# A change to a kernel

A Trainium2 kernel in Tile. Each change is traced through the code before it is run; then its result is given, and at the end why.

## The inputs

From the reference program:

~~~python
D_MODEL = 1024
BATCH = 1
SEQ = 1024
DEPTH = 2
HEAD_DIM = 64
N_A_LAYERS = DEPTH // 2
N_B_LAYERS = DEPTH - N_A_LAYERS
MAIN_W = (3 * D_MODEL) // 4
DIFF_HEADS = MAIN_W // (2 * HEAD_DIM)
DIFF_W = DIFF_HEADS * 2 * HEAD_DIM
SB_HEADS = MAIN_W // HEAD_DIM
SB_W = SB_HEADS * HEAD_DIM
MEM_HEADS = 4
MEM_LEN = 256
MEM_W = D_MODEL - MAIN_W
MEM_HEAD_DIM = MEM_W // MEM_HEADS
MIX_W = DIFF_W + MEM_W
A_IN = 3 * DIFF_W + MEM_W + MIX_W
B_IN = SB_W + MEM_W + MIX_W
ROPE_DIM = HEAD_DIM // 4
ROPE_THETA = 500000.0
BLOCK = 128
EPS = 1e-6
kernel_name = "yoco_diffattn_stickbreak_memory_hybrid"
_drawn_inputs = setup_inputs
def setup_inputs(seed: int = 0) -> dict:
    key = jax.random.key(seed)
    ks = jax.random.split(key, 24)
    nrm = lambda k, shape: jax.random.normal(k, shape, jnp.float32)
    gain = lambda k, shape: 1.0 + 0.02 * nrm(k, shape)
    s_in = D_MODEL ** -0.5
    return {
        "x": nrm(ks[0], (BATCH, SEQ, D_MODEL)),
        "mem": nrm(ks[1], (BATCH, MEM_LEN, D_MODEL)),
        "positions": jnp.broadcast_to(jnp.arange(SEQ, dtype=jnp.int32), (BATCH, SEQ)),
        "a_norm": gain(ks[2], (N_A_LAYERS, D_MODEL)),
        "a_w_in": nrm(ks[3], (N_A_LAYERS, D_MODEL, A_IN)) * s_in,
        "a_q_norm": gain(ks[4], (N_A_LAYERS, HEAD_DIM)),
        "a_k_norm": gain(ks[5], (N_A_LAYERS, HEAD_DIM)),
        "a_lambda_q1": 0.1 * nrm(ks[6], (N_A_LAYERS, HEAD_DIM)),
        "a_lambda_k1": 0.1 * nrm(ks[7], (N_A_LAYERS, HEAD_DIM)),
        "a_lambda_q2": 0.1 * nrm(ks[8], (N_A_LAYERS, HEAD_DIM)),
        "a_lambda_k2": 0.1 * nrm(ks[9], (N_A_LAYERS, HEAD_DIM)),
        "a_subln": gain(ks[10], (N_A_LAYERS, 2 * HEAD_DIM)),
        "a_w_out": nrm(ks[11], (N_A_LAYERS, MIX_W, D_MODEL)) * (MIX_W ** -0.5),
        "kv_norm": gain(ks[12], (D_MODEL,)),
        "w_kv_shared": nrm(ks[13], (D_MODEL, 2 * SB_W)) * s_in,
        "b_norm": gain(ks[14], (N_B_LAYERS, D_MODEL)),
        "b_w_in": nrm(ks[15], (N_B_LAYERS, D_MODEL, B_IN)) * s_in,
        "b_w_out": nrm(ks[16], (N_B_LAYERS, MIX_W, D_MODEL)) * (MIX_W ** -0.5),
        "mem_norm": gain(ks[17], (DEPTH, D_MODEL)),
        "mem_w_kv": nrm(ks[18], (DEPTH, D_MODEL, 2 * MEM_W)) * s_in,
        "mem_q_norm": gain(ks[19], (DEPTH, MEM_HEAD_DIM)),
        "mem_k_norm": gain(ks[20], (DEPTH, MEM_HEAD_DIM)),
    }
def setup_inputs(seed=0):
    import zlib
    import numpy as np
    out = dict(_drawn_inputs(seed))
    spreads = {}
    factors = {'a_norm': 3.328,
     'a_q_norm': 7.348,
     'a_k_norm': 6.316,
     'a_lambda_q1': 5.236,
     'a_lambda_k2': 8.0,
     'a_subln': 6.139,
     'kv_norm': 8.0,
     'b_norm': 8.0,
     'mem_norm': 8.0,
     'mem_q_norm': 8.0,
     'mem_k_norm': 8.0}
    for name, (base, spread) in spreads.items():
        noise = np.random.default_rng([zlib.crc32(name.encode()), seed]).standard_normal(out[name].shape)
        drawn = base * np.exp(spread * noise) if base else spread * noise
        out[name] = __import__('jax').numpy.asarray(drawn.astype(out[name].dtype))
    for name, factor in factors.items():
        out[name] = (out[name] * factor).astype(out[name].dtype)
    return out
~~~

## The kernel

This version passes the check below. Parts that the changes do not touch are left out, as marked.

~~~python
from contextlib import ExitStack
import concourse.bass as bass
import concourse.tile as tile
from concourse import mybir
from concourse._compat import with_exitstack
from concourse.masks import make_identity
F32 = mybir.dt.float32
F32R = mybir.dt.float32r
BF16 = mybir.dt.bfloat16
AF = mybir.ActivationFunctionType
ALU = mybir.AluOpType
AX = mybir.AxisListType
PSUM = bass.MemoryType.PSUM
EPS = 1e-6
LAMBDA_INIT = 0.2
NEG = -1e30
HP = 150
NH = 6
TWO_PI = 6.283185307179586476925286766559
GA, GKV, GB, GM, GS = 0, 8, 16, 24, 40
def _parts(value, bits, n):
    import math
    out = []
    for _ in range(n):
        m, e = math.frexp(value)
        q = math.ldexp(math.floor(m * 2 ** bits), e - bits)
        out.append(q)
        value -= q
        if value <= 0.0:
            break
    return out
@with_exitstack
def trunk(ctx: ExitStack, tc: tile.TileContext, xT, memT, pos, gains, vecs, wA, wAm, wAg, wAo,
          wB, wBm, wBg, wBo, wM, invf, out):
    nc = tc.nc
    P = 128
    V, S, G, T = nc.vector, nc.scalar, nc.gpsimd, nc.tensor
    cst = ctx.enter_context(tc.tile_pool(name="cst", bufs=1))
    hp = ctx.enter_context(tc.tile_pool(name="hp", bufs=2))
    wp = ctx.enter_context(tc.tile_pool(name="wp", bufs=11))
    rawp = ctx.enter_context(tc.tile_pool(name="rawp", bufs=4))
    kp = ctx.enter_context(tc.tile_pool(name="kp", bufs=3))
    vp = ctx.enter_context(tc.tile_pool(name="vp", bufs=3))
    qp = ctx.enter_context(tc.tile_pool(name="qp", bufs=4))
    ep = ctx.enter_context(tc.tile_pool(name="ep", bufs=4))
    wtp = ctx.enter_context(tc.tile_pool(name="wtp", bufs=2))
    wk = ctx.enter_context(tc.tile_pool(name="wk", bufs=2))
    sm = ctx.enter_context(tc.tile_pool(name="sm", bufs=4))
    slp = ctx.enter_context(tc.tile_pool(name="slp", bufs=5))
    drp = ctx.enter_context(tc.tile_pool(name="drp", bufs=1, space=bass.MemoryType.DRAM))
    psc = ctx.enter_context(tc.tile_pool(name="psc", bufs=3, space=PSUM))
    ppj = ctx.enter_context(tc.tile_pool(name="ppj", bufs=2, space=PSUM))
    ptr = ctx.enter_context(tc.tile_pool(name="ptr", bufs=3, space=PSUM))
    y_dr = [drp.tile([2, 8, P, 512], F32, name=f"y_dr{l}") for l in range(2)]
    kv_dr = drp.tile([P, 2, 512], F32, name="kv_dr")
    x1_dr = drp.tile([2, P, 8, 512], F32, name="x1_dr")
    ident0 = ep.tile([P, P], F32, name="ident0", tag="e")
    make_identity(nc, ident0)
    identR = cst.tile([P, P], F32R, name="identR")
    V.tensor_copy(identR, ident0)
    identF = identR.bitcast(F32)
    maskA = cst.tile([P, 512], BF16, name="maskA")
# ... lines 63 to 65 left out
    onesD = cst.tile([P, 1], F32, name="onesD")
    V.memset(onesD, 1.0 / 1024.0)
    onesV = cst.tile([P, 1], F32, name="onesV")
    V.memset(onesV, 1.0 / 128.0)
    mhalf = cst.tile([P, 8], F32, name="mhalf")
    V.memset(mhalf, -0.5)
    warm = cst.tile([P, 1], F32, name="warm")
    S.activation(warm, mhalf[:, :1], AF.Sin)
    gn = cst.tile([P, 41], F32, name="gn")
    nc.scalar.dma_start(gn, gains)
    vb = cst.tile([P, 6, 64], F32, name="vb")
    pos_i = cst.tile([P, 8], mybir.dt.int32, name="pos_i")
    def tt(eng, out_, a, b, op):
        eng.tensor_tensor(out_, a, b, op)
    def urgent(off=HP):
        return tc.high_priority(offset=off)
    def rsqrt_pool(t, n):
        with urgent():
            G.tensor_tensor(t, t, mhalf[:, :n], ALU.pow)
    def load_w(src, n, gcols=(), way="pool", raw=None):
        if raw is None:
            raw = rawp.tile([P, 384], F32, name="raw", tag="raw")
            nc.sync.dma_start(raw[:, :n], src)
        w = wp.tile([P, 2, 384], F32R, name="w", tag="w")
# ... lines 90 to 103 left out
    def load_packed(src, gbase=None, way="pool"):
        ws = []
        flat = src.rearrange("p k m -> p (k m)")
        for i, k0 in enumerate((0, 3, 6)):
            n = min(3, 8 - k0)
            gc = ()
            if gbase is not None:
                gc = [(j * P, (j + 1) * P, gn[:, gbase + k0 + j:gbase + k0 + j + 1]) for j in range(n)]
            ws.append(load_w(flat[:, k0 * P:(k0 + n) * P], n * P, gc, way))
        return lambda part, kt: ws[kt // 3][:, part, (kt % 3) * P:(kt % 3 + 1) * P]
    r_t = [cst.tile([P, 8], F32, name=f"r_t{l}") for l in range(2)]
    er_t = [cst.tile([P, 8], F32, name=f"er_t{l}") for l in range(2)]
    rb = cst.tile([P, 1024], F32, name="rb")
    def squares(a, x, k, eng=None):
        t = a[:, 1 if k else 0, :]
        S.activation(t, x, AF.Square)
        if k:
            tt(eng or V, a[:, 0, :], a[:, 0, :], t, ALU.add)
    def load_x(src, c, gbase, l, hs, parts, st=None):
        st = {} if st is None else st
        def piece(k0, m, pool):
            if k0 == 0:
                hs[c] = hp.tile([P, 2, 8, 512], F32R, name="h", tag="h")
                if l == 0:
                    st["a"] = kp.tile([P, 2, 512], F32, name="accs", tag="k")
            h = hs[c]
            xs = pool.tile([P, m, 512], F32, name="xs", tag="wT" if pool is wtp else "e")
# ... lines 131 to 144 left out
        def norms():
            ms = ptr.tile([P, 512], F32, name="ms", tag="tr")
            for b in range(4):
                T.matmul(ms[:, b:b + 1], st["a"][:, 0, b * P:(b + 1) * P], onesD, start=True, stop=True)
            V.tensor_scalar(r, ms[:, :4], EPS, None, ALU.add)
            V.tensor_scalar(er_t[l][:, 4 * c:4 * c + 4], r, EPS, None, ALU.mult)
            rsqrt_pool(r, 4)
        def rows():
            t = ptr.tile([P, 512], F32, name="rows", tag="tr")
            for b in range(4):
                T.matmul(t[:, b * P:(b + 1) * P], r[:, b:b + 1].broadcast_to([P, P]), identF,
                         start=True, stop=True)
            S.copy(rb[:, c * 512:(c + 1) * 512], t)
# ... lines 158 to 160 left out
    rope = cst.tile([P, 2, 8, 2, 16], F32, name="rope", tag="tab")
    cg, sg = rope[:, 0], rope[:, 1]
    keep = {}
    def stick_mask():
        m = keep["m"] = cst.tile([P, 1024], BF16, name="stick", tag="tab")
        G.memset(m, 0.0)
        G.affine_select(out=m[:, 896:], in_=m[:, 896:], pattern=[[-1, P]], compare_op=ALU.is_gt, fill=1.0,
                        base=0, channel_multiplier=1)
    def rope_tables():
        tab = vp.tile([P, 12, 64], F32, name="tab", tag="v")
# ... lines 171 to 179 left out
        MAGIC = 12582912.0
# ... lines 181 to 209 left out
    nlam = cst.tile([P, 1], F32, name="nlam")
    def lambdas():
        lv = ep.tile([P, 6, 64], F32, name="lv", tag="e")
        nc.scalar.dma_start(lv[:, 0:4, :], vecs[6:10].partition_broadcast(P))
        t = lv[:, 4:6, :]
        d = sm.tile([P, 2], F32, name="ld", tag="ld", bufs=1)
        for i in range(2):
            tt(V, t[:, i, :], lv[:, 2 * i, :], lv[:, 2 * i + 1, :], ALU.mult)
        V.tensor_reduce(d, t, AX.X, ALU.add)
        S.activation(d, d, AF.Exp)
        tt(V, nlam, d[:, 1:2], d[:, 0:1], ALU.subtract)
        V.tensor_scalar(nlam, nlam, LAMBDA_INIT, None, ALU.subtract)
    def new_nat():
        return wk.tile([P, 4, 4, 64], F32R, name="nat", tag="nat", bufs=3)
    for t_ in [new_nat() for _ in range(3)]:
        G.memset(t_.bitcast(F32), 0.0)
    def head_sums(ps):
        sq = wk.tile([P, 256], F32, name="sq", tag="sq")
        S.activation(sq, ps[:, :256], AF.Square, scale=0.125)
        ss = sm.tile([P, 4], F32, name="ss", tag="ss")
        V.tensor_reduce(ss, sq.rearrange("p (g d) -> p g d", d=64), AX.X, ALU.add)
        return ss
    def head_rs(ps, er, ss=None):
        ss = head_sums(ps) if ss is None else ss
        V.tensor_scalar(ss, ss, er, None, ALU.add)
        rsqrt_pool(ss, 4)
        return ss
    def split4(A3, scale=None, eng=None):
        nat = new_nat()
        hi, lo = nat[:, :, 0:2, :], nat[:, :, 2, :]
        twice = A3.unsqueeze(2).broadcast_to([P, 4, 2, 64])
        one = nat[:, :, 1, :].bitcast(F32)
        if scale is None:
            S.copy(hi, twice)
            tt(eng or G, lo, A3, one, ALU.subtract)
        else:
            S.activation(hi, twice, AF.Copy, scale=scale)
            V.scalar_tensor_tensor(lo, A3, scale, one, ALU.mult, ALU.subtract)
        return nat
    def turn_q(nat, g):
        bank = ptr.tile([P, 512], F32, name="tb", tag="tr")
        for i in range(4):
            T.transpose(bank.bitcast(F32R)[:, i * P:(i + 1) * P],
                        nat[:, g + i // 2, 2 * (i % 2):2 * (i % 2) + 2, :], identR)
        q = qp.tile([P, 4, P], F32R, name="q", tag="q")
        with urgent():
            S.copy(q, bank.rearrange("p (g t) -> p g t", g=4))
        return q
    def turn_k(nat, g):
        bank = ptr.tile([P, 512], F32, name="ta", tag="tr")
        for i in range(2):
            T.transpose(bank.bitcast(F32R)[:, i * P:(i + 1) * P], nat[:, g + i, 1:3, :], identR)
        return bank[:, :256].rearrange("p (g t) -> p g t", g=2)
    C512, C384, C256 = 648, 489, 327
    def mixed(main, fill):
        r = []
        tm, tf = sum(c for c, _ in main) or 1, sum(c for c, _ in fill) or 1
        i = j = 0
        dm = df = 0.0
        while i < len(main) or j < len(fill):
            if j >= len(fill) or (i < len(main) and dm / tm <= df / tf):
                r.append(main[i])
                i, dm = i + 1, dm + main[i][0]
            else:
                r.append(fill[j])
                j, df = j + 1, df + fill[j][0]
        return r
    def merge(main, fill):
        for _, f in mixed(main, fill):
            f()
    def mm3(o, a, b, first, last):
        T.matmul(o, a[0], b[0], start=first, stop=False)
        T.matmul(o, a[0], b[1], start=False, stop=False)
        T.matmul(o, a[1], b[0], start=False, stop=last)
    def P_chunks(u, b, hs):
        st = {}
        def go(kt):
            if kt == 0:
                st["ps"] = ppj.tile([P, 512], F32, name="pq", tag="pj")
            h, tok, w = hs[b // 4], slice((b % 4) * P, (b % 4 + 1) * P), u.ws[kt]
            mm3(st["ps"][:, :u.n], (h[:, 0, kt, tok], h[:, 1, kt, tok]), (w[:, 0, :u.n], w[:, 1, :u.n]),
                kt == 0, kt == 7)
            if kt == 7:
                u.evac(b, st["ps"])
        c = C384 if u.n == 384 else C256
        return [(c, lambda kt=kt: go(kt)) for kt in range(8)]
    def first_P(u, hs):
        st = []
        def go(kt):
            if kt == 0:
                st.extend(psc.tile([P, 512], F32, name="pq0", tag="sc") for _ in range(3))
                st.append(ptr.tile([P, 512], F32, name="pq0", tag="tr"))
            for b in range(4):
                h, tok, w = hs[0], slice(b * P, (b + 1) * P), u.ws[kt]
                mm3(st[b][:, :u.n], (h[:, 0, kt, tok], h[:, 1, kt, tok]), (w[:, 0, :u.n], w[:, 1, :u.n]),
                    kt == 0, kt == 7)
        def ev(b):
            u.evac(b, st[b], ss[b])
        ss = {}
        def sums(b):
            ss[b] = head_sums(st[b])
# ... lines 311 to 313 left out
    def gate_chunks(l, t, wf, hs, c, split=False):
        st = {}
        def go(kt):
            if kt == 0:
                st["ps"] = ppj.tile([P, 512], F32, name="pg", tag="pj")
            f, h, ps = wf[t], hs[c], st["ps"]
            mm3(ps, (f(0, kt), f(1, kt)), (h[:, 0, kt, :], h[:, 1, kt, :]), kt == 0, kt == 7)
            if kt == 7 and not split:
                evac()
        def evac():
            ps = st["ps"]
            tok = slice(c * 512, c * 512 + 512)
            sl = silu[(l, t, c)] = slp.tile([P, 512], F32, name="sl", tag="sl")
            if l == 0:
                tt(V, sl, ps, rb[:, tok], ALU.mult)
                for o in (0, 256):
                    g = sl[:, o:o + 256]
                    a = wk.tile([P, 256], F32, name="ga", tag="tmp")
                    e = wk.tile([P, 256], F32, name="ge", tag="tmp")
# ... lines 333 to 343 left out
    def silu_cols(l, t, c):
        return silu[(l, t, c // 2)][:, c % 2 * 256:c % 2 * 256 + 256]
    def T_chunks(u, b):
        def keys():
            t = turn_k(u.nat[b], 2)
            o = (b % 4) * P
            with urgent():
                S.copy(u.k[b // 4][:, :, o:o + P], t)
        def queries():
            u.q[b] = turn_q(u.nat.pop(b), 0)
        return [(150, keys), (280, queries)]
    def pieces_of(b):
        L = (b + 1) * P
        return [(o, min(512, L - o)) for o in range(0, L, 512)]
    def scores(u, c, b, i):
        o, n = pieces_of(b)[i]
        q, k = u.q[b], u.k[i]
        sc = psc.tile([P, 512], F32, name="sc", tag="sc")
        m = max(n, 256)
        T.matmul(sc[:, :m], q[:, 2 * c, :], k[:, c, :m], start=True, stop=False)
        T.matmul(sc[:, :m], q[:, 2 * c + 1, :], k[:, c, :m], start=False, stop=True)
        return sc[:, :n]
    def scores_cost(n):
        return 2 * 0.4245 * max(n, 256) + 30
    def to_wT(w, nk, wT, qo, k0=0):
        t = ptr.tile([P, 512], F32, name="tw", tag="tr")
        for j in range(nk):
            T.transpose(t[:, j * P:(j + 1) * P], w[:, j * P:(j + 1) * P], identF)
        t3 = t[:, :nk * P].rearrange("p (k q) -> p k q", k=nk)
        hi = wT[:, 0, k0:k0 + nk, qo:qo + P]
        with urgent():
            S.copy(hi, t3)
            tt(V, wT[:, 1, k0:k0 + nk, qo:qo + P], t3, hi.bitcast(F32), ALU.subtract)
    def new_wT(n):
        return [wtp.tile([P, 2, 4, 256], F32R, name="wT", tag="wT") for _ in range(n)]
# ... lines 379 to 381 left out
        def go(g):
            if b % 2 == 0 and g == 0:
                u.wT = new_wT(ng)
                k = 2 * cc + 1
                G.memset(u.wT[k // 4][:, :, k % 4, 0:P].bitcast(F32), 0.0)
            n = min(4, b + 1 - 4 * g)
            to_wT(u.w[key][:, g * 512:g * 512 + n * P], n, u.wT[g], (b % 2) * P)
            if g == (b + 4) // 4 - 1:
                u.w.pop(key)
        return [(109 * min(4, b + 1 - 4 * g), lambda g=g: go(g)) for g in range((b + 4) // 4)]
    def store_y(l, t, c, y):
        nc.sync.dma_start(y_dr[l][c // 2, t, :, (c % 2) * 256:(c % 2) * 256 + 256], y)
    splits = {}
    def y_split(l, c):
        if (l, c) not in splits:
            splits[(l, c)] = hp.tile([P, 2, 8, 512], F32R, name="yh", tag="h")
        return splits[(l, c)]
    def halves(l, t, c, P0, P1):
        tmp = wk.tile([P, 256], F32, name="tmp", tag="tmp")
        y = wk.tile([P, 256], F32, name="y", tag="y")
        S.copy(tmp[0:64, :], P0[64:128, :])
        S.copy(tmp[64:128, :], P1[0:64, :])
        tt(V, y[0:64, :], P0[0:64, :], tmp[0:64, :], ALU.add)
        tt(V, y[64:128, :], P1[64:128, :], tmp[64:128, :], ALU.add)
        tt(G, y, y, silu_cols(l, t, c), ALU.mult)
        yh = y_split(l, c // 2)
        o = slice(c % 2 * 256, c % 2 * 256 + 256)
        S.copy(yh[:, 0, t, o], y)
        tt(G, yh[:, 1, t, o], y, yh[:, 0, t, o].bitcast(F32), ALU.subtract)
    rmem = cst.tile([P, 2], F32, name="rmem")
    ermem = cst.tile([P, 2], F32, name="ermem")
    class MemUnit:
        n = 256
        def __init__(self, l):
            self.l = l
            self.nat, self.q, self.w = {}, {}, {}
        def kv_products(self, banks):
            l = self.l
            st = {}
            def go(kt):
                if kt == 0:
                    pool, tag = banks
                    st["ps"] = [pool.tile([P, 512], F32, name="pm", tag=tag) for _ in range(2)]
                    if l == 0:
                        st["acc"] = wk.tile([P, 256], F32, name="accm", tag="y")
                x = rawp.tile([P, 384], F32, name="raw", tag="raw")[:, :256]
                nc.sync.dma_start(x, memT[:, kt, :])
                g = gn[:, GM + 8 * l + kt:GM + 8 * l + kt + 1]
                hm = wp.tile([P, 2, 384], F32R, name="hm", tag="w")
# ... lines 431 to 438 left out
                both = slp.tile([P, 512], F32, name="wkv", tag="sl")
                nc.sync.dma_start(both, wM[l, :, kt, :])
                ws = [load_w(None, 256, way=("act" if l == 0 else "vector", "vector")[i], raw=both[:, 256 * i:256 * i + 256]) for i in range(2)]
                for mb in range(2):
                    tok = slice(mb * P, mb * P + P)
                    for i in range(2):
                        mm3(st["ps"][mb][:, 256 * i:256 * i + 256], (hm[:, 0, tok], hm[:, 1, tok]),
                            (ws[i][:, 0, :256], ws[i][:, 1, :256]),
                            kt == 0 and i == 0, kt == 7 and i == 1)
            def take():
                if l == 0:
                    ms = ptr.tile([P, 512], F32, name="ms", tag="tr")
# ... lines 451 to 456 left out
                for mb in range(2):
                    raw = slp.tile([P, 512], F32, name="kvp", tag="sl")
# ... lines 459 to 463 left out
        def kv_chunks(self):
            l = self.l
            st = {}
            def stats():
                self.km = kp.tile([P, 4, 256], F32R, name="km", tag="k")
                self.vm = vp.tile([P, 2, 4, 2, 64], F32R, name="vm", tag="v")
                st["nat"] = []
                for mb in range(2):
                    ps = self.kv[mb]
                    if l == 1:
                        ps = slp.tile([P, 512], F32, name="kvm", tag="sl")
# ... lines 475 to 485 left out
            def prep(mb):
                st["t", mb] = split4(st["nat"][mb], eng=V)
            def turn(mb, i):
                ta = turn_k(st["t", mb], 2 * i)
                S.copy(self.km[:, 2 * i:2 * i + 2, mb * P:mb * P + P], ta)
# ... lines 491 to 493 left out
        def evac(self, b, ps):
            l = self.l
            rs = head_rs(ps, er_t[l][:, b:b + 1])
            A = wk.tile([P, 256], F32, name="A", tag="A")
            A3 = A.rearrange("p (g d) -> p g d", d=64)
            tt(V, A3, ps[:, :256].rearrange("p (g d) -> p g d", d=64),
               vb[:, 2 + 2 * l, :].unsqueeze(1).broadcast_to([P, 4, 64]), ALU.mult)
            tt(V, A3, A3, rs[:, :4].unsqueeze(2).broadcast_to([P, 4, 64]), ALU.mult)
            self.nat[b] = split4(A3)
        def T(self, b):
            def go(i):
                if i == 0:
                    self.q[b] = []
                self.q[b].append(turn_q(self.nat[b], 2 * i))
                if i == 1:
                    self.nat.pop(b)
            return [(280, lambda i=i: go(i)) for i in range(2)]
        def S(self, b):
            st = {}
            def go(i):
                if i == 0:
                    st["e"] = ep.tile([P, 1032], F32, name="e", tag="e")
                    st["l"] = sm.tile([P, 4], F32, name="ls", tag="ls")
                sc = psc.tile([P, 512], F32, name="sc", tag="sc")
                q, km = self.q[b], self.km
                for j in range(2):
                    o = sc[:, j * 256:(j + 1) * 256]
                    for s in range(2):
                        T.matmul(o, q[j][:, 2 * i + s, :], km[:, 2 * j + i, :], start=(s == 0), stop=(s == 1))
                nm = sm.tile([P, 2], F32, name="nm", tag="nm")
                V.tensor_reduce(nm, sc.rearrange("p (h m) -> p h m", h=2), AX.X, ALU.max, negate=True)
                e, ls = st["e"][:, 512 * i:512 * i + 512], st["l"][:, 2 * i:2 * i + 2]
                for j in range(2):
                    sl = slice(j * 256, (j + 1) * 256)
                    S.activation(e[:, sl], sc[:, sl], AF.Exp, bias=nm[:, j:j + 1], accum_out=ls[:, j:j + 1])
                V.reciprocal(ls, ls)
                for j in range(2):
# ... lines 531 to 537 left out
        def W(self, b):
            def go(i):
                if b % 2 == 0 and i == 0:
                    self.wT = new_wT(2)
                to_wT(self.w[b][:, i * 512:(i + 1) * 512], 4, self.wT[i], (b % 2) * P)
                if i == 1:
                    self.w.pop(b)
            def av(i):
                t = ptr.tile([P, 512], F32, name="av", tag="tr")
                for h in range(2):
                    o = t[:, h * 256:(h + 1) * 256]
                    for kb in range(2):
                        st = self.vm[:, kb, 2 * i + h, :, :]
                        wt = self.wT[h][:, :, 2 * i + kb, :]
                        T.matmul(o, st, wt[:, 0, :], start=(kb == 0), stop=False)
                        T.matmul(o, st, wt[:, 1, :], start=False, stop=(kb == 1))
                halves(self.l, 6 + i, b // 2, t[:, 0:256], t[:, 256:512])
            r = [(436, lambda i=i: go(i)) for i in range(2)]
            return r, ([(872, lambda i=i: av(i)) for i in range(2)] if b % 2 else []), []
    class DiffUnit:
        n = 384
        def __init__(self, h):
            self.h = h
            self.k, self.v, self.nat, self.q, self.w, self.l2 = [], [], {}, {}, {}, {}
        def evac(self, b, ps, ss=None):
            if b % 4 == 0:
                self.k.append(kp.tile([P, 2, 512], F32R, name="k", tag="k"))
                self.v.append(vp.tile([P, 4, 2, P], F32R, name="v", tag="v"))
            r = r_t[0][:, b:b + 1]
            rs = head_rs(ps, er_t[0][:, b:b + 1], ss)
            A = wk.tile([P, 256], F32, name="A", tag="A")
            B = wk.tile([P, 64], F32, name="B", tag="B", bufs=1)
# ... lines 570 to 588 left out
        def T(self, b):
            return T_chunks(self, b)
        def S(self, b):
            L = (b + 1) * P
# ... lines 593 to 595 left out
            def go(c, i):
                if c == 0 and i == 0:
                    if b % 2 == 0:
                        self.l2[b // 2] = sm.tile([P, 2], F32, name="l2", tag="l2")
                    st["l"] = sm.tile([P, 2, 2], F32, name="lsd", tag="ls")
                if i == 0:
                    st["m"] = sm.tile([P, 2], F32, name="nmd", tag="nm")
                    st["sc"] = []
                sc = scores(self, c, b, i)
                st["sc"].append(sc)
                nm, n = st["m"], ps[i][1]
                if i < len(ps) - 1:
                    V.reduce_max(nm[:, 1:2], sc, AX.X)
                    return
                V.tensor_tensor_reduce(sc, sc, maskA[:, 512 - n:], 1.0, NEG, ALU.add, ALU.max, nm[:, 0:1])
                V.tensor_scalar(nm[:, 0:1], nm[:, 0:1], nm[:, 1:2] if two else -1.0, -1.0 if two else None,
                                ALU.max if two else ALU.mult, ALU.mult if two else ALU.bypass)
                e = ep.tile([P, 1032], F32, name="e", tag="e")
                st["e"].append(e)
                for j, (o, n) in enumerate(ps):
                    S.activation(e[:, o:o + n], st["sc"][j], AF.Exp, bias=nm[:, 0:1],
                                 accum_out=st["l"][:, j, c:c + 1])
                if c == 0:
# ... lines 619 to 623 left out
                rat = sm.tile([P, 1], F32, name="rat", tag="rat")
# ... lines 625 to 631 left out
        def W(self, b):
# ... lines 633 to 637 left out
            def av(k0, k1):
                if k0 == 0:
                    st["av"] = ptr.tile([P, 512], F32, name="av", tag="tr")
# ... lines 641 to 649 left out
                sq = wk.tile([P, 256], F32, name="sqo", tag="sq")
                S.activation(sq, o, AF.Square)
                og = wk.tile([P, 256], F32, name="og", tag="y")
                V.scalar_tensor_tensor(og, o, gn[:, GS:GS + 1], silu_cols(0, self.h, c), ALU.mult, ALU.mult)
                st["sq"], st["og"] = sq, og
            def fin1():
                sp = ptr.tile([P, 512], F32, name="st", tag="tr")
                for j in range(2):
                    T.matmul(sp[:, j:j + 1], st["sq"][:, j * P:(j + 1) * P], onesV, start=True, stop=True)
                rr = sm.tile([P, 2], F32, name="rr", tag="rr")
                tt(V, rr, sp[:, :2], self.l2.pop(c), ALU.add)
                rsqrt_pool(rr, 2)
                st["rr"] = rr
            def fin2():
                bc = ptr.tile([P, 512], F32, name="bc", tag="tr")
                for j in range(2):
                    T.matmul(bc[:, j * P:(j + 1) * P], st["rr"][:, j:j + 1].broadcast_to([P, P]), identF,
                             start=True, stop=True)
                y = st["og"]
                V.scalar_tensor_tensor(y, y, 1.0 - LAMBDA_INIT, bc[:, :256], ALU.mult, ALU.mult)
                store_y(0, self.h, c, y)
            return (r, [(654, lambda k=k: av(k, k + 2)) for k in range(0, b + 1, 2)], [(20, fin1), (440, fin2)])
    class StickUnit:
        n = 384
        def __init__(self, h):
            self.h = h
            self.k, self.v, self.nat, self.q, self.w = [], [], {}, {}, {}
        def evac(self, b, ps):
            if b % 4 == 0:
                self.k.append(kp.tile([P, 2, 512], F32R, name="k", tag="k"))
                self.v.append(vp.tile([P, 4, 4, 64], F32R, name="v", tag="v"))
            r = r_t[1][:, b:b + 1]
            self.nat[b] = split4(ps[:, :256].rearrange("p (g d) -> p g d", d=64), r)
            v = self.v[b // 4][:, b % 4, :, :]
            pv = ps[:, 256:384].rearrange("p (c d) -> p c d", c=2)
            S.activation(v[:, 0:4:3, :], pv, AF.Copy, scale=r)
            V.scalar_tensor_tensor(v[:, 1:3, :], pv, r, v[:, 0:4:3, :].bitcast(F32), ALU.mult, ALU.subtract)
        def T(self, b):
            return T_chunks(self, b)
        def S(self, bc):
            b, c = bc
            L = (b + 1) * P
            ps = pieces_of(b)
            st = {}
            def go(i):
                if i == 0:
                    st["b"] = ep.tile([P, 1032], F32, name="be", tag="e")
                    st["u"] = ep.tile([P, 1032], F32, name="u", tag="e")
                be, u = st["b"], st["u"]
                o, n = ps[i]
                sc = scores(self, c, b, i)
                S.activation(u[:, o:o + n], sc, AF.Sigmoid, scale=-0.125)
                S.activation(be[:, o:o + n], sc, AF.Sigmoid, scale=0.125)
                if i < len(ps) - 1:
                    return
                V.memset(u[:, L:L + 1], 1.0)
                with urgent():
                    G.affine_select(out=be[:, L - P:L], in_=be[:, L - P:L], pattern=[[-1, P]],
                                    compare_op=ALU.is_gt, fill=0.0, base=0, channel_multiplier=1)
                V.tensor_tensor_scan(u[:, 0:L][:, ::-1], u[:, 0:L][:, ::-1],
                                     keep["m"][:, 1024 - L:1024][:, ::-1], 1.0, ALU.mult, ALU.max)
                tt(V, be[:, :L], be[:, :L], u[:, 1:L + 1], ALU.mult)
                self.w[bc] = be
                if c == 1:
                    self.q.pop(b)
            return [(scores_cost(n), lambda i=i: go(i)) for i, (o, n) in enumerate(ps)]
        def W(self, bc):
            b, c = bc
            cc = b // 2
            r = causal_wT(self, b, bc)
            if b % 2 == 0:
                return r, [], []
            def av(k0, k1):
                if c == 0 and k0 == 0:
                    self.avt = wk.tile([P, 256], F32, name="avt", tag="tmp")
                if k0 == 0:
                    self.avp = ptr.tile([P, 512], F32, name="av", tag="tr")
                o = self.avp[:, :256]
                for kb in range(k0, k1):
                    v = self.v[kb // 4][:, kb % 4, 2 * c:2 * c + 2, :]
                    wt = self.wT[kb // 4][:, :, kb % 4, :]
                    T.matmul(o, v, wt[:, 0, :], start=(kb == 0), stop=False)
                    T.matmul(o, v, wt[:, 1, :], start=False, stop=(kb == b))
                if k1 <= b:
                    return
                if c == 0:
                    self.y = wk.tile([P, 256], F32, name="y", tag="y")
                tmp = self.avt
                lo, hi = (slice(0, 64), slice(64, 128))
                d, s_ = (lo, hi) if c == 0 else (hi, lo)
                S.copy(tmp[d, :], o[s_, :])
                tt(V, self.y[d, :], o[d, :], tmp[d, :], ALU.add)
                if c == 1:
                    tt(G, self.y, self.y, silu_cols(1, self.h, cc), ALU.mult)
                    store_y(1, self.h, cc, self.y)
            return r, [(436, lambda k=k: av(k, k + 2)) for k in range(0, b + 1, 2)], []
    def out_proj(l, c, wo):
        st = {}
        x1_st[c] = st
        def load(t):
            yh = y_split(l, c)
            ys = vp.tile([P, 2, 512], F32, name="ys", tag="v")
            nc.sync.dma_start(ys, y_dr[l][c, t:t + 2].rearrange("t p n -> p t n"))
            if l == 0:
                for j in range(2):
                    G.tensor_scalar(yh[:, 0, t + j, :], ys[:, j, :], 1.0, 0.0, ALU.mult, ALU.add)
                    tt(G, yh[:, 1, t + j, :], ys[:, j, :], yh[:, 0, t + j, :].bitcast(F32), ALU.subtract)
            else:
                S.copy(yh[:, 0, t:t + 2, :], ys)
                tt(V, yh[:, 1, t:t + 2, :], ys, yh[:, 0, t:t + 2, :].bitcast(F32), ALU.subtract)
        def go(m, i):
            if i == 0:
                st["f", m] = load_packed(wo[m], way="act" if m < 2 else "vector")
                st["ps", m] = ppj.tile([P, 512], F32, name="po", tag="pj")
                if m % 2 == 0:
                    st["res"] = vp.tile([P, 2, 512], F32, name="res", tag="v")
                    nc.sync.dma_start(st["res"], (xT[c] if l == 0 else x1_dr[c])[:, m:m + 2, :])
            f, yh, ps = st["f", m], y_split(l, c), st["ps", m]
            mm3(ps, (f(0, i), f(1, i)), (yh[:, 0, i, :], yh[:, 1, i, :]), i == 0, i == 7)
            if i == 7:
                res = st["res"][:, m % 2, :]
                tt(V, res, ps, res, ALU.add)
                if l == 0:
                    if m == 0:
                        st["a"] = kp.tile([P, 2, 512], F32, name="accs", tag="k")
                    squares(st["a"], res, m)
                    if m % 2:
                        nc.sync.dma_start(x1_dr[c, :, m - 1:m + 1, :], st["res"])
                else:
                    nc.sync.dma_start(out[c, m], res)
        return ([(0, lambda t=t: load(t)) for t in (0, 2, 4)],
                [(C512, lambda m=m, i=i: go(m, i)) for m in range(8) for i in range(8)])
    def spread(a, b):
        return [x for i in range(len(a)) for x in [a[i]] + b[i * len(b) // len(a):(i + 1) * len(b) // len(a)]]
    def plan(l, mem, hs):
        wq, wg, wm = (wA, wAg, wAm) if l == 0 else (wB, wBg, wBm)
        gl = None if l == 0 else GB
        gm = () if l == 0 else [(0, 256, GB)]
        gh = () if l == 0 else [(0, 128, GB), (128, 384, GKV)]
        U = DiffUnit if l == 0 else StickUnit
        groups = [U(h) for h in range(NH)] + [mem]
        wf, fills, ts, ss = {}, {}, {}, {}
        def add(d, n, items):
            d.setdefault(n, []).extend(items)
        def load_gate(t):
            return [(0, lambda: wf.__setitem__(t, load_packed(wg[t], gl)))]
        def load_u(u, ways=("pool",) * 8):
            u.ws = [None] * 8
            src, n, gb = (wm, 256, gm) if u is mem else (wq[u.h], 384, gh)
            def go(kt):
                gc = [(a, b, gn[:, g + kt:g + kt + 1]) for a, b, g in gb]
                u.ws[kt] = load_w(src[:, kt, :], n, gc, ways[kt])
            return [(0, lambda kt=kt: go(kt)) for kt in range(8)]
        def gates(t):
            return gate_chunks(l, t, wf, hs, 0) + gate_chunks(l, t, wf, hs, 1)
        for g, u in enumerate(groups):
            t = 6 if u is mem else u.h
            for b in range(8):
                n = 8 * g + b
                s = n - 3
                early = l == 0 and n < 4
                if g == 0:
                    if b == 0:
                        if l == 0:
                            a, hsum, e = first_P(u, hs)
                            r, more, pieces1, st0, lam, s1 = start0(u, wq[0], a, load_gate(0))
                            g0, g1 = (gate_chunks(l, t, wf, hs, c, True) for c in range(2))
                            add(fills, 0, r + more + hsum + g0[:5] + st0[:1] + g0[5:8] + pieces1 + g1[:3] + st0[1:] + g0[8:] + e + lam)
                            add(fills, 1, g1[3:8])
                            norms1 = s1[:1], s1[1:] + g1[8:]
                        else:
                            first[l] = load_u(u, ("vector", "vector", "vector", "pool") * 2)
                            add(fills, s, load_gate(0))
                    if l == 1 and b == 3:
                        add(fills, s, gates(0))
                elif b == 0:
                    gs = gates(t)
                    if u is mem:
                        a, (p, e) = mem.kv_chunks()
                        turned = p[:1] + e[:1] + p[1:] + e[1:]
                        if l == 0:
                            kv = mem.kv_products((ppj, "pj"))
                            add(fills, s, kv[:2] + spread(kv[2:], load_u(u)))
                            add(fills, s + 1, a + load_gate(6) + gs[:8] + spread(gs[8:], turned))
                        else:
                            add(fills, s - 1, a)
                            add(fills, s, spread(spread(gs, turned), load_u(u)))
                    else:
                        add(fills, s, spread(gs, load_u(u)))
                elif b == 4 and u is mem:
                    add(fills, s, load_gate(7) + gates(7))
                if not early:
                    p = P_chunks(u, b, hs)
                    if l == 0 and n == 4:
                        p = norms1[0] + p[:6] + norms1[1] + p[6:]
                    add(fills, s, p)
                if b == 5 and g + 1 < len(groups) - (l == 0):
                    add(fills, s, load_gate(6 if groups[g + 1] is mem else groups[g + 1].h))
                add(ts, 1 + n // 2 if early else n - 1, u.T(b))
                if isinstance(u, StickUnit):
                    if b % 2:
                        add(ss, n, [(u, (b - 1, 0)), (u, (b, 0))])
                        add(ss, n + 1, [(u, (b - 1, 1)), (u, (b, 1))])
                else:
                    add(ss, 2 + n // 2 if early else n, [(u, b)])
        return fills, ts, ss
    def start0(u, wq, products, more):
        pieces, stats = load_x(xT[0], 0, GA, 0, hs0, ((1, ep), (1, ep), (2, ep), (4, wtp)))
        pieces1, stats1 = load_x(xT[1], 1, GA, 0, hs0, ((4, wtp), (2, ep), (2, ep)))
        u.ws = []
        raws = []
        def w(kt):
            if kt < 4:
                u.ws.append(load_w(wq[:, kt, :], 384))
                return
            if kt % 2 == 0:
                raws.append(vp.tile([P, 2, 384], F32, name="raw2", tag="v"))
                nc.sync.dma_start(raws[-1], wq[:, kt:kt + 2, :])
            u.ws.append(load_w(None, 384, raw=raws[-1][:, kt % 2, :]))
        r = []
        for kt in range(8):
            if kt == 2:
                r.append((0, rope_tables))
            if kt in (0, 1, 2, 4):
                r.append(pieces[(0, 1, 2, 4).index(kt)])
            r.append((0, lambda kt=kt: w(kt)))
            r.append(products[kt])
        return r, more, pieces1, stats, [(0, lambdas)], stats1
    first = {}
    def run_layer(l, mem, planned, early, tail):
        fills, ts, ss = planned
        fins = []
        lag = 2 - l
        for n in range(min(fills), max(ss) + lag + 2):
            main = list(early.get(n, []))
            ws, avs = [], []
            nf = []
            for u, a in ss.get(n - lag, []):
                r, av, fin = u.W(a)
                ws.append(r)
                avs.append(av)
                nf += fin
            sc = [u.S(a) for u, a in ss.get(n, [])]
            T_ = ts.get(n, [])
            flat = lambda x: [z for y in x for z in y]
            if l == 0:
                sc = flat(sc)
                ws, avs = flat(ws), flat(avs)
                if n >= 48:
                    main += fins[:1] + ws + sc[:2] + avs + fins[1:] + sc[2:] + T_
                else:
                    main += fins[:1] + ws + T_ + sc[:2] + avs + fins[1:] + sc[2:]
            else:
                if n < 47:
                    order = [T_] + ws[:1] + sc[:1] + ws[1:2] + sc[1:2] + avs + sc[2:] + ws[2:]
                else:
                    order = ws + sc + [T_] + avs
                main += flat(order)
            fins = nf
            merge(main, fills.get(n, []) + tail.get(n, []))
        for _, f in fins:
            f()
    x1_st = {}
    hs0, hs1 = [None, None], [None, None]
    mems = [MemUnit(0), MemUnit(1)]
    NS = 8 * (NH + 1)
    def ends(l, wo):
        load0, go0 = out_proj(l, 0, wo)
        load1, go1 = out_proj(l, 1, wo)
        tail = {NS - 5: load0, NS - 3: go0[0:6] + go0[8:14], NS - 2: go0[6:8] + go0[14:24],
                NS - 1: go0[24:36], NS: load1 + go0[36:48], NS + 1: go0[48:64]}
        return tail, go0[64:], go1
    tail, go0, go1 = ends(0, wAo)
    run_layer(0, mems[0], plan(0, mems[0], hs0), {}, tail)
    planned = plan(1, mems[1], hs1)
    kv = mems[1].kv_products((psc, "sc"))
    p0, s0 = load_x(x1_dr[0], 0, None, 1, hs1, ((2, ep),) * 4, x1_st[0])
    p1, s1 = load_x(x1_dr[1], 1, None, 1, hs1, ((2, ep),) * 4, x1_st[1])
    rest = p0 + go1[:24] + s0[:1] + go1[24:32] + s0[1:] + go1[32:57] + first[1] + go1[57:]
    merge(kv, go0 + rest[:-8])
    merge([], rest[-8:])
    merge([], p1)
    stick_mask()
    tail, go0, go1 = ends(1, wBo)
    run_layer(1, mems[1], planned, {-1: s1[:1], 0: s1[1:]}, tail)
    merge([], go0 + go1)
def _layout(inputs):
    import numpy as np
    f = {k: np.asarray(v) for k, v in inputs.items()}
    c = np.ascontiguousarray
    def kt(w):
        return w.reshape(8, 128, -1).transpose(1, 0, 2)
    def mt(w):
        return c(w.reshape(8, 128, 8, 128).transpose(2, 1, 0, 3))
    a = {}
    x = f["x"][0]
    a["xT"] = c(x.reshape(2, 512, 8, 128).transpose(0, 3, 2, 1))
    a["memT"] = c(kt(f["mem"][0].T))
    a["pos"] = c(f["positions"][0].reshape(8, 128).T)
    cols = [f["a_norm"][0], f["kv_norm"], f["b_norm"][0], f["mem_norm"][0], f["mem_norm"][1]]
    a["gains"] = c(np.concatenate([v.reshape(8, 128).T for v in cols] + [f["a_subln"][0][:, None]], axis=1))
    a["vecs"] = c(np.stack([f["a_q_norm"][0], f["a_k_norm"][0], f["mem_q_norm"][0], f["mem_k_norm"][0],
                            f["mem_q_norm"][1], f["mem_k_norm"][1], f["a_lambda_q1"][0],
                            f["a_lambda_k1"][0], f["a_lambda_q2"][0], f["a_lambda_k2"][0]]))
    w = f["a_w_in"][0]
    heads = []
    for h in range(6):
        s = [w[:, o + k * 384 + h * 64:o + k * 384 + h * 64 + 64] for o in (0, 768) for k in (0, 1)]
        heads.append(kt(np.concatenate(s + [w[:, 1536 + h * 128:1536 + h * 128 + 128]], axis=1)))
    a["wA"] = c(np.stack(heads))
    a["wAm"] = c(kt(w[:, 2304:2560]))
    a["wAg"] = mt(w[:, 2560:3584])
    a["wAo"] = mt(f["a_w_out"][0])
    w, s = f["b_w_in"][0], f["w_kv_shared"]
    heads = []
    for h in range(6):
        o = slice(h * 128, h * 128 + 128)
        heads.append(kt(np.concatenate([w[:, :768][:, o], s[:, :768][:, o], s[:, 768:][:, o]], axis=1)))
    a["wB"] = c(np.stack(heads))
    a["wBm"] = c(kt(w[:, 768:1024]))
    a["wBg"] = mt(w[:, 1024:2048])
    a["wBo"] = mt(f["b_w_out"][0])
    a["wM"] = c(np.stack([kt(f["mem_w_kv"][l]) for l in range(2)]))
    a["invf"] = (np.float32(500000.0) ** (-np.arange(0, 16, 2, dtype=np.float32) / np.float32(16))).astype(np.float32)
    return a
_INS = ["xT", "memT", "pos", "gains", "vecs", "wA", "wAm", "wAg", "wAo", "wB", "wBm", "wBg", "wBo", "wM", "invf"]
def kernel(**inputs):
    import numpy as _np
    import concourse.bacc as _bacc
    import concourse.tile as _tile
    from concourse import mybir as _mybir
    from concourse.bass_utils import run_bass_kernel_spmd as _run
    lay = _layout(inputs)
    nc = _bacc.Bacc("TRN2", target_bir_lowering=False, num_devices=1)
    arrays, args = {}, []
    for name in _INS:
        a = lay[name]
        arrays[f"in_{name}_dram"] = a
        args.append(nc.dram_tensor(f"in_{name}_dram", a.shape, _mybir.dt.from_np(a.dtype), kind="ExternalInput").ap())
    args.append(nc.dram_tensor("out_0_dram", (2, 8, 128, 512), _mybir.dt.from_np(_np.dtype("float32")), kind="ExternalOutput").ap())
    with _tile.TileContext(nc, schedule_with_timeline_sim=True) as tc:
        with tc.manual_schedule(engines={_mybir.EngineType.PE}):
            trunk(tc, *args)
    r = _run(nc, [arrays], core_ids=[0])
    o = r.results[0]["out_0_dram"]
    return _np.ascontiguousarray(o.transpose(0, 3, 1, 2).reshape(1, 1024, 1024))
~~~

## The check

Each version is built for the chip and then run in the instruction-level simulator with its race detector on. The run must end, and the outputs must be finite and agree with the reference within bounds. A version can fail by a data race, a semaphore race, a deadlock, NaN or inf, wrong values, a read of memory that it has not written, or a refusal by the build. The simulator fills memory that was never written with NaN and refuses most reads of bytes that still belong to an earlier tile. Tile gives a tile its slot at its first write; tiles of one tag take their slots in the order in which the code first writes them, while other ready work may be reordered; a deadlock over slots is found when the kernel is built. The race detector takes semaphore waits and drains, with what follows from them, as order. Queue order serves between TensorE's matmuls and transposes, except in the row-tile case below; on another engine it does not order a compute instruction's write after an earlier compute instruction's read, whatever the distance. It also counts as data races, when nothing orders them, two engines on one PSUM bank and 32-partition quadrant, reads included; two matmuls from different row tiles of one tiling mode into one bank and quadrant; and two Pool instructions in which different Q7 cores both read or both write the same 16 partitions, the cores being counted from each operand's start partition. A wait on an engine's compute instruction covers its earlier compute instructions. Most reads of SBUF or PSUM bytes last written under another tensor's name are refused, padding included.

## Change 1, to the kernel above

~~~diff
--- before.py
+++ after.py
@@ -896,9 +896,10 @@
                 sc = flat(sc)
                 ws, avs = flat(ws), flat(avs)
                 if n >= 48:
-                    main += fins[:1] + ws + sc[:2] + avs + fins[1:] + sc[2:] + T_
+                    main += fins[:1] + sc[:1] + ws + avs + fins[1:] + sc[1:] + T_
                 else:
-                    main += fins[:1] + ws + T_ + sc[:2] + avs + fins[1:] + sc[2:]
+                    x = [T_, []] if n % 4 == 0 or n < 4 else [[], T_]
+                    main += fins[:1] + x[0] + sc[:2] + ws + x[1] + avs + fins[1:] + sc[2:]
             else:
                 if n < 47:
                     order = [T_] + ws[:1] + sc[:1] + ws[1:2] + sc[1:2] + avs + sc[2:] + ws[2:]
~~~

### Trace

1. One hunk, in `run_layer`, layer 0 only.
- For `n >= 48`, `ws + sc[:2] + avs` becomes `sc[:1] + ws + avs`, and `T_` stays last.
- For `n < 48`, `sc[:2]` moves ahead of `ws`. `T_` goes first when `n % 4 == 0 or n < 4`, otherwise between `ws` and `avs`.
- Tags touched include `e` (ep, 4 slots), `sc` (psc, 3), `tr`, `wT`, `q`, `k`, `ls`, `nm`. No instruction, operand or size is added.

2. Are any items lost or duplicated? `sc[:1] + sc[1:]` and `sc[:2] + sc[2:]` cover the list, and `T_` sits in exactly one of `x[0]`, `x[1]`. The item set is the same as before.

3. Which work falls in which step (`lag = 2`)?
- Early blocks: `ts[1] = T(0),T(1)`, `ts[2] = T(2),T(3)`, `ss[2] = S(0),S(1)`, `ss[3] = S(2),S(3)`.
- From block 4 on: T(m) runs at step m-1, S(m) at step m, W(m) at step m+2.
- S at step n needs T from step n-1, which is complete in either position.
- Step 4 holds W(0) and W(1). Step 5 holds W(2) and W(3).

4. Does T(n+1) ahead of `ws` block on a tile that `ws` frees?
- `q` tiles are freed by scores of earlier steps, and `tr` banks by T's own `S.copy`.
- At `n % 4 == 0` the keys copy writes into a `k` tile first written at step n-1. At n = 4, T(5) writes `k[1]`, first written by T(4) at step 3.
- First writes of `k` fall at `n % 4 == 3`, where `T_` now follows `sc[:2]`, so they come later than before relative to the readers of older `k` tiles. No cycle arises here.

5. The PE order is fixed by `tc.manual_schedule(engines={_mybir.EngineType.PE})`. An `e` tile that waits on a slot freed only by later PE work therefore deadlocks if PE stalls first.
- Each `go(c, last)` writes one `e = ep.tile([P, 1032], F32, name="e", tag="e")`, so a block has two, e0 and e1.
- The lines that combine them into `self.w[b]` (619 to 631) are left out.
- One weight tile per block survives until the `to_wT` transposes in W read it.

6. Middle trip, n = 6 (b = 6, two pieces).
- Live `e` tiles at entry: w(4) and w(5).
- `sc[:2]` is (c=0, i=0) and (c=0, i=1). It takes 2 `sc` banks and writes e0, giving 3 `e` tiles.
- `ws` then frees w(4), and `sc[2:]` writes e1, giving 3 again. This fits in 4.

7. n = 8 to 11 (b = 0 to 3, one piece).
- `sc[:2]` holds both c, so e0 and e1 are written before `ws`.
- w(n-2) + w(n-1) + e0 + e1 = 4, which fits exactly, with 2 `sc` banks.

8. Early trips.
- n = 2: S(0) writes 2 tiles and keeps 1, then S(1) brings the peak to 3.
- n = 3: w0 and w1 are live. S(2) peaks at 4 and keeps 3. S(3) writes e0(3) as the fourth tile, and e1(3) is a fifth.
- The passing code has this same count, so it needs resolving on the spot. There the Exp into e1(3) waits, while PE goes on to step 4, whose `ws` comes first. W(0) frees w0, the Exp runs, and its `sc` bank is released.

9. n = 4 after the change. The order is T(5), then `sc[:2]` = S(4) (c=0, i=0) and (c=0, i=1), then `ws`.
- `sc` banks: one is held by S(3) c=1, whose Exp is waiting for an `e` slot. S(4) takes two more, for a total of 3 of `bufs=3`.
- S(3) c=0's bank is freed once e0(3) is written, which needs only the slot freed by S(2)'s combine.
- PE therefore issues all four score matmuls and reaches W(0).

10. Does T(5) or W(0) stall behind the waiting Exp?
- T(5) takes `tr` banks, and W(0) takes `tr` and `wT`. Their `S.copy` evacuations are on ScalarE, which is not in the manual schedule, so that ready work can pass the blocked Exp.
- W(0)'s transposes alone free w0.
- e1(3) is then written, and the combine frees one tile. W(1) frees w1, and e0(4) gets its slot.

11. Do fills merged ahead of W(0) at step 4 need `e` or `sc`? `fills[4]` is P_chunks of block 7 on `pj`. Its evac needs a `nat` slot (3), which T(5) frees, and T(5) now comes first. The `n < 4` rule keeps T first at steps 1 to 3 as well.

12. `nat` at steps where T is late, for example n = 5.
- evac(8) is the last fill item. It needs the `nat` slot of block 5, already freed at step 4.
- The evac does not hold up PE until `pj` cycles round.

13. n ≥ 48.
- MemUnit `S.go(0)` first writes one `e` tile. w(n-2) + w(n-1) + 1 = 3 of 4, with 1 `sc` bank.
- At n = 48 and 49 the older tiles are w(46) and w(47), so the count is the same.
- `avs` still follows `ws`, which writes `wT`.

14. `ls` and `nm` have 4 slots each and short lives. At step 4, `nm` holds S(3) c=1 and S(4) c=0. `ls` holds S(3) and S(4). Both fit.

15. Races: Tile derives the waits between conflicting accesses to a tile from the traced order. Python order still puts each writer before its reader: T before S by one step, and S before W by two.

16. Weighing the findings, the only credible fault is a slot deadlock at step 4, where `e` is oversubscribed by one and `sc` is exactly full. `psc = ... bufs=3` closes it by letting PE reach W(0). The left-out combine lines leave some doubt on the `e` count. The version is expected to pass.

Verdict before the run: it passes the check (chance of passing: 72 in 100).

### Result

The version passed the check. It also gave the right result on a Trainium2 chip.

## Why change 1 passed

A near version read memory that it had not written, or went out of bounds:

~~~text
RuntimeError: Attempt to read data for sbuf tensor k_662 (id: 96) accessed memory that's potentially conflicting with
  - accs_148 (line 128, id: 29)
~~~

From that version to this one:

~~~diff
--- before.py
+++ after.py
@@ -899,5 +899,6 @@
                     main += fins[:1] + sc[:1] + ws + avs + fins[1:] + sc[1:] + T_
                 else:
-                    main += fins[:1] + sc[:2] + ws + T_ + avs + fins[1:] + sc[2:]
+                    x = [T_, []] if n % 4 == 0 or n < 4 else [[], T_]
+                    main += fins[:1] + x[0] + sc[:2] + ws + x[1] + avs + fins[1:] + sc[2:]
             else:
                 if n < 47:
~~~

The deciding access is the padded key read in `scores`. With `m = max(n, 256)`, both matmuls read `k[:, c, :m]`. For a block with `b % 4 == 0` the last piece has n = 128, so columns 128 to 255 of that `k` tile are read too. They belong to block b+1 and are written by `S.copy(u.k[b // 4][:, :, o:o + P], t)` in T(b+1), which is `T_` of the same step.

The rule comes from the code and the message: most reads of bytes last written under another tensor's name are refused, padding included. The kernel above met it because `T_` always preceded `sc[:2]` for `n < 48`. The change keeps it with `[T_, []] if n % 4 == 0`, at steps 4, 8, ..., 44 (11 steps). Block 0 of the first head is covered by T(0) and T(1) at step 1.

The near version traced `sc[:2]` before `T_` at every such step. At step 4, S(4) has pieces (0, 512) and (512, 128) and reads `u.k[1]` before T(5) writes it. The message names a `k` tile read over bytes of `accs`, which shares `tag="k"`. `k_662` is likely that `u.k[1]`.

`return sc[:, :n]` drops the extra columns, so the near version's values are likely unharmed on a chip (not run).

The trace in hindsight. The outcome was reached by a wrong cause. Step 16 ranked a slot deadlock as "the only credible fault", and no step examined the padded `k` read.

- Step 3, "complete in either position": at `n % 4 == 0`, S(n) also reads columns 128 to 255 from T(n+1) of the same step.
- Step 4, "where `T_` now follows `sc[:2]`": not at step 3, where `k[1]` is first written and `n < 4` keeps `T_` first.
- Step 15, "T before S by one step": there the gap is zero steps.
- Step 11, "which T(5) frees": with 3 slots and one `nat` per block, evac(7) takes block 4's slot, freed at step 3.

Steps 5 to 10 and 13 rested on left-out lines for the `e` count, and steps 11 and 12 for `nat`. The pass settles that no slot deadlock arises.

To carry over. When a change reorders a producer and a consumer within one step, compare the width the consumer really reads (here `max(n, 256)`) with the columns written so far under that tile's name. Test each new condition such as `n % 4 == 0` by asking which read it keeps behind its write.
